# A change to a kernel

A Trainium2 kernel in raw Bass. Each change is traced through the code before it is run; then its result is given, and at the end why.

## The inputs

From the reference program:

~~~python
D_MODEL = 1024
BATCH = 1
SEQ = 256
DEPTH = 1
DEC_BATCH = 8
DEC_SEQ = 1
PAST_LEN = 2048
PAGE_SIZE = 128
A_WIDTH = D_MODEL // 2
A_HEADS = 8
A_HEAD_DIM = A_WIDTH // A_HEADS
B_WIDTH = D_MODEL - A_WIDTH
B_GROUPS = 8
MIX_WIDTH = A_WIDTH + B_WIDTH
IN_WIDTH = 2 * A_WIDTH + 3 * B_WIDTH
CHUNK = 128
CONV_W = 3
N_MEM = 256
X_HEADS = 4
X_HEAD_DIM = D_MODEL // X_HEADS
N_EXPERTS = 32
TOP_K = 4
D_EXPERT = D_MODEL
SWIGLU_LIMIT = 7.0
SWIGLU_ALPHA = 1.702
MOE_BLOCK = 128
EPS = 1e-5
kernel_name = "hybrid_spatialgate_shortconv_memxattn_moe_step"
_drawn_inputs = setup_inputs
def setup_inputs(seed: int = 0) -> dict:
    key = jax.random.key(seed)
    ks = jax.random.split(key, 32)
    f32 = jnp.float32
    nrm = lambda k, shape, s: jax.random.normal(k, shape, f32) * s
    gain = lambda k, shape: 1.0 + 0.05 * jax.random.normal(k, shape, f32)
    return {
        "x_prompt": nrm(ks[0], (BATCH, SEQ, D_MODEL), 1.0),
        "x_sample": nrm(ks[1], (DEC_BATCH, DEC_SEQ, D_MODEL), 1.0),
        "mem_prompt": nrm(ks[2], (BATCH, N_MEM, D_MODEL), 1.0),
        "cache_mem_k": nrm(ks[3], (DEPTH, DEC_BATCH, N_MEM, X_HEADS, X_HEAD_DIM), 1.0),
        "cache_mem_v": nrm(ks[4], (DEPTH, DEC_BATCH, N_MEM, X_HEADS, X_HEAD_DIM), 1.0),
        "state_conv": nrm(ks[5], (DEPTH, DEC_BATCH, CONV_W - 1, B_WIDTH), 1.0),
        "g_mix": gain(ks[6], (DEPTH, D_MODEL)),
        "w_in": nrm(ks[7], (DEPTH, D_MODEL, IN_WIDTH), D_MODEL ** -0.5),
        "g_v": gain(ks[8], (DEPTH, A_HEADS, A_HEAD_DIM)),
        "w_spatial": nrm(ks[9], (DEPTH, A_HEADS, CHUNK, CHUNK), CHUNK ** -0.5),
        "b_spatial": gain(ks[10], (DEPTH, A_HEADS, CHUNK)),
        "w_conv": nrm(ks[11], (DEPTH, CONV_W, B_WIDTH), CONV_W ** -0.5),
        "w_out": nrm(ks[12], (DEPTH, MIX_WIDTH, D_MODEL), MIX_WIDTH ** -0.5),
        "g_xattn": gain(ks[13], (DEPTH, D_MODEL)),
        "g_mem": gain(ks[14], (DEPTH, D_MODEL)),
        "w_q": nrm(ks[15], (DEPTH, D_MODEL, D_MODEL), D_MODEL ** -0.5),
        "w_k": nrm(ks[16], (DEPTH, D_MODEL, D_MODEL), D_MODEL ** -0.5),
        "w_v": nrm(ks[17], (DEPTH, D_MODEL, D_MODEL), D_MODEL ** -0.5),
        "w_xo": nrm(ks[18], (DEPTH, D_MODEL, D_MODEL), D_MODEL ** -0.5),
        "g_moe": gain(ks[19], (DEPTH, D_MODEL)),
        "w_router": nrm(ks[20], (DEPTH, D_MODEL, N_EXPERTS), D_MODEL ** -0.5),
        "b_router": nrm(ks[21], (DEPTH, N_EXPERTS), 0.01),
        "w_gate_up": nrm(ks[22], (DEPTH, N_EXPERTS, D_MODEL, 2 * D_EXPERT), D_MODEL ** -0.5),
        "b_gate_up": nrm(ks[23], (DEPTH, N_EXPERTS, 2 * D_EXPERT), 0.02),
        "w_down": nrm(ks[24], (DEPTH, N_EXPERTS, D_EXPERT, D_MODEL), D_EXPERT ** -0.5),
        "b_down": nrm(ks[25], (DEPTH, N_EXPERTS, D_MODEL), 0.02),
        "g_final": gain(ks[26], (D_MODEL,)),
    }
def setup_inputs(seed=0):
    import zlib
    import numpy as np
    out = dict(_drawn_inputs(seed))
    spreads = {}
    factors = {'g_xattn': 4.064, 'b_gate_up': 6.075, 'b_down': 7.036, 'b_router': 3.082}
    for name, (base, spread) in spreads.items():
        noise = np.random.default_rng([zlib.crc32(name.encode()), seed]).standard_normal(out[name].shape)
        drawn = base * np.exp(spread * noise) if base else spread * noise
        out[name] = __import__('jax').numpy.asarray(drawn.astype(out[name].dtype))
    for name, factor in factors.items():
        out[name] = (out[name] * factor).astype(out[name].dtype)
    return out
~~~

## The kernel

This version passes the check below. Parts that the changes do not touch are left out, as marked.

~~~python
from contextlib import ExitStack
import numpy as np
import concourse.bass as bass
from concourse import mybir
from concourse.alu_op_type import AluOpType as ALU
ACT = mybir.ActivationFunctionType
F32 = mybir.dt.float32
I32 = mybir.dt.int32
AX = mybir.AxisListType
P = 128
D = 1024
KT = D // P
NP_ = 256
NS = 8
T = NP_ + NS
TT = 3
NMEM = 256
HEADS = 4
NE = 32
TOPK = 4
SLOTS = 64
RING = 12
SLOT = 2048
UNITS = 6
RING_UNITS = 8
STEP_AT = [4, 10, 16, 22]
ROWS_GU = 2
ROWS_DN = 4
EPS = 1e-5
LIMIT = 7.0
ALPHA = 1.702
PARAM_WIDTH = [("g_mix", 8), ("g_xattn", 8), ("g_mem", 8), ("g_moe", 8), ("g_final", 8), ("g_v", 4),
               ("w_conv", 12), ("w00", 4), ("state", 64), ("b_sp", 512), ("router", 256), ("b_router", 32),
               ("b_gu", 512)]
PARAM_AT = {}
# ... lines 36 to 39 left out
NPARAM = _at
NGAIN = PARAM_AT["g_v"][0]
IN_CHUNKS = [2, 3, 0, 1, 4, 5, 8, 9, 6, 7]
FRONT_CHUNKS = ([("w_k", c) for c in range(4)] + [("w_v", c) for c in range(4)]
# ... lines 44 to 46 left out
NF = len(FRONT_CHUNKS)
CHUNK_AT = {key: n for n, key in enumerate(FRONT_CHUNKS)}
FIRST_PARTS = [(0, 2), (2, 4), (4, 8)]
GROUPS = ([("k", 0), ("k", 1), ("k", 2), "mem_ssq"] + [("k", m) for m in range(3, 8)]
          + [("v", 0, t) for t in range(2)] + ["ssq0"] + [("v", c, t) for c in range(1, 4) for t in range(2)]
          + [("in", m) for m in range(4, 8)] + [("in", m) for m in range(4)]
          + [("vssq", m) for m in range(4)] + [("in", m) for m in range(8, 12)]
          + [("vtok", c) for c in range(2)] + [("in", m) for m in range(16, 20)]
          + [("sg", m) for m in range(4)] + [("in", m) for m in range(12, 16)]
          + [("out", m) for m in range(8)] + [("q", 0), "ssq1"] + [("q", m) for m in range(1, 8)]
          + [("s", t, h) for t in range(2) for h in range(2)] + ["sS"] + [("pT", h) for h in range(4)]
          + [("o", m) for m in range(4)] + ["pST"] + [("o", m) for m in range(4, 8)] + ["oS", "oST"] + [("xo", m) for m in range(8)]
          + ["lg", "ssq2", "lgT"] + [("htok", n) for n in range(6)] + ["rank", ("ga", 0), "free0", "free1", "gT"] + [("ga", n) for n in range(1, 4)])
G = {name: n for n, name in enumerate(GROUPS)}
NG = len(GROUPS)
CONSTS = 10
Y_PARTS = [(0, 2), (2, 4), (4, 6), (6, 7), (7, 8)]
def build(nc, x_t, mem_t, w_k, w_v, w_in, w_out, w_q, w_xo, kc, vc, w_gu, w_dn, params, ws_t,
          b_down, y_t, mk_t, mv, conv_p, conv_s, chunk_v):
    front_dram = {"w_k": w_k, "w_v": w_v, "w_in": w_in, "w_out": w_out, "w_q": w_q, "w_xo": w_xo,
                  "kc": kc, "vc": vc}
    with ExitStack() as ctx:
        def sb(name, shape, dt=F32):
            return ctx.enter_context(nc.sbuf_tensor(name, shape, dt))
        def sem(name):
            return ctx.enter_context(nc.semaphore(name))
        ring = sb("ring", [P, RING, SLOT])
        resid = sb("resid", [P, KT, T])
        par = sb("par", [P, NPARAM])
        ones = sb("ones", [P, P])
        ident = sb("ident", [P, P])
        before = sb("before", [P, P])
        blocks = sb("blocks", [P, P])
        slot_i = sb("slot_i", [P, SLOTS], I32)
        slot_no = sb("slot_no", [P, SLOTS])
        limit_i = sb("limit_i", [P, 4], I32)
        limits = sb("limits", [P, 4])
# ... lines 84 to 90 left out
        gate = sb("gate", [P, TT, NE])
        iters = sb("iters", [1, 2], I32)
        arena = sb("arena", [P, 22200])
        def view(at, *shape):
            n = int(np.prod(shape))
            v = arena[:, at:at + n]
            if len(shape) == 2:
                v = v.rearrange("p (a b) -> p a b", a=shape[0])
            elif len(shape) == 3:
                v = v.rearrange("p (a b c) -> p a b c", a=shape[0], b=shape[1])
            elif len(shape) == 4:
                v = v.rearrange("p (a b c d) -> p a b c d", a=shape[0], b=shape[1], c=shape[2])
            return v
# ... lines 104 to 170 left out
        xg = [view(at, KT, 2 * SLOTS), view(h_at, KT, 2 * SLOTS)]
        assert at + D <= h_at
        gu_sb = view(h_at + D, D)
# ... lines 174 to 181 left out
        ps = ctx.enter_context(nc.psum_tensor("ps", [P, 8, 512], F32))
        def bank(name):
            return ps[:, G[name] % 8, :]
        def par_of(name):
            a, b = PARAM_AT[name]
            return par[:, a:b]
# ... lines 188 to 199 left out
        unit_landed = [sem(f"unit_landed{n}") for n in range(RING_UNITS)]
# ... lines 201 to 206 left out
        grp = sem("grp")
        emptied = sem("emptied")
# ... lines 209 to 241 left out
        gate_ready = sem("gate_ready")
# ... lines 243 to 249 left out
        rank_cut = sem("rank_cut")
        w_used = sem("w_used")
        gu_done = sem("gu_done")
        gu_copied = sem("gu_copied")
        t_done = sem("t_done")
        t_read = sem("t_read")
# ... lines 256 to 260 left out
        d_done = sem("d_done")
        y_left = sem("y_left")
        y_right = sem("y_right")
        side_filled = sem("side_filled")
        side_copied = sem("side_copied")
        c_filled = sem("c_filled")
        c_added = sem("c_added")
        final_ssq = sem("final_ssq")
        y_done = sem("y_done")
        rstd_spread = sem("rstd_spread")
        ga_filled = sem("ga_filled")
        ga_copied = sem("ga_copied")
        half_used = sem("half_used")
        half_landed = sem("half_landed")
        last_landed = sem("last_landed")
        block = ctx.enter_context(nc.Block())
        def front_free(eng, n):
            kind, c = FRONT_CHUNKS[n]
            if kind == "kc" and c < NS - 1:
                eng.wait_ge(kc_used, c + 1)
            elif kind == "vc" and c < NS - 1:
                eng.wait_ge(vc_used, c + 1)
            else:
                last = {"w_k": ("k", 2 * c + 1), "w_v": ("v", c, 1), "w_in": ("in", 2 * c + 1),
                        "w_out": ("out", 2 * c + 1), "w_q": ("q", 2 * c + 1), "w_xo": ("xo", 2 * c + 1),
                        "kc": "sS", "vc": "oS"}[kind]
                eng.wait_ge(grp, G[last] + 1)
        def unit_buffer(n):
            if n < 2:
                return arena[:, unit_at[n]:unit_at[n] + 2 * SLOT]
            s = (NF + 2 * (n - 2)) % RING
            return ring[:, s:s + 2, :].rearrange("p a n -> p (a n)")
        def columns(t, first):
            pairs = t[:].rearrange("p a (q c) -> p a q c", c=2)
            return pairs[:, :, bass.ds(first, 1), :].rearrange("p a q c -> p a (q c)")
        def hot(t):
            return t[:].rearrange("p a (e s) -> p a e s", e=2)
        @block.sync
        def _(sp):
            for part, (k, k_end) in enumerate(FIRST_PARTS):
                sp.dma_start(mem_raw[:, k:k_end, :], mem_t[:, k:k_end, :]).then_inc(mem_in[part], 16)
                sp.dma_start(ring[:, 0, 256 * k:256 * k_end], w_k[0, :, 256 * k:256 * k_end]).then_inc(
                    landed[0] if part == 2 else part_landed[part], 16)
            for n, (kind, c) in enumerate(FRONT_CHUNKS):
# ... lines 305 to 310 left out
                sp.dma_start(ring[:, n % RING, :], front_dram[kind][c]).then_inc(landed[n % RING], 16)
            def gate_up(expert, number, u):
                n = number % RING_UNITS
                rows = w_gu[bass.ds(expert, 1), 2 * u:2 * u + 2].rearrange("a k p n -> (a k p) n")
                src = rows.rearrange("(p j) n -> p (j n)", j=ROWS_GU)
                sp.dma_start(unit_buffer(n), src).then_inc(unit_landed[n], 16)
            def down_rows(expert, u):
                rows = w_dn[bass.ds(expert, 1), 4 * u:4 * u + 4].rearrange("a k p n -> (a k p) n")
                return rows.rearrange("(p j) n -> p (j n)", j=ROWS_DN)
            def down(expert, number, u):
                n = number % RING_UNITS
                sp.dma_start(unit_buffer(n), down_rows(expert, u)).then_inc(unit_landed[n], 16)
            def first_units(n):
                if n == 0:
                    sp.wait_ge(grp, G["sS"] + 1)
                    sp.wait_ge(mix_stored, 48)
                elif n == 1:
                    sp.wait_ge(grp, G[("o", 7)] + 1)
                    sp.wait_ge(kv_stored, 32)
                else:
                    front_free(sp, NF - RING + 2 * (n - 2))
                    front_free(sp, NF - RING + 2 * (n - 2) + 1)
                gate_up(n // 4, n, n % 4)
            def unit_free(e, n):
                if n == 0:
                    sp.wait_ge(w_used, e * 4 - 1)
                elif n == 1:
                    sp.wait_ge(d_done, e - 1)
                elif n == 5:
                    sp.wait_ge(gu_done, e + 1)
                else:
                    sp.wait_ge(w_used, e * 4 + n - 2)
            def step(e, i, expert, next_expert):
                for n in range(UNITS):
                    unit_free(e, n)
                    if n < 4:
                        gate_up(next_expert, STEP_AT[i] + n, n)
                    else:
                        down(expert, STEP_AT[i] + n, n - 4)
            for n in range(RING_UNITS):
                first_units(n)
            sp.wait_ge(half_used, 1)
            sp.dma_start(unit_buffer(0)[:, 0:SLOT], down_rows(0, 0)[:, 0:SLOT]).then_inc(half_landed, 16)
            sp.wait_ge(w_used, 1)
            sp.dma_start(unit_buffer(0)[:, SLOT:2 * SLOT], down_rows(0, 0)[:, SLOT:2 * SLOT]).then_inc(unit_landed[0], 16)
            sp.wait_ge(w_used, 2)
            down(0, RING_UNITS + 1, 1)
            sp.wait_ge(w_used, 3)
            gate_up(2, STEP_AT[1], 0)
            sp.wait_ge(gu_done, 1)
            gate_up(2, STEP_AT[1] + 1, 1)
            for n in range(2, UNITS):
                unit_free(1, n)
                if n < 4:
                    gate_up(2, STEP_AT[1] + n, n)
                else:
                    down(1, STEP_AT[1] + n, n - 4)
            for e in range(2, 4):
                step(e, e, e, e + 1)
            with sp.Fori(1, NE // 4 - 1) as turn:
                for i in range(4):
                    step(turn * 4 + i, i, turn * 4 + i, turn * 4 + i + 1)
            for i in range(3):
                step(NE - 4 + i, i, NE - 4 + i, NE - 3 + i)
            sp.wait_ge(iters_ready, 2)
            end = sp.value_load(iters[0:1, 0:1], min_val=8, max_val=40)
            turns = sp.value_load(iters[0:1, 1:2], min_val=7, max_val=39)
            with sp.If(end > 8):
                with sp.Fori(1, end >> 3) as again:
                    step(again * NE - 1, 3, NE - 1, 0)
                    with sp.Fori(0, NE // 4 - 1) as turn:
                        for i in range(4):
                            step(again * NE + turn * 4 + i, i, turn * 4 + i, turn * 4 + i + 1)
                    for i in range(3):
                        step(again * NE + NE - 4 + i, i, NE - 4 + i, NE - 3 + i)
            sp.wait_ge(w_used, turns * 16 + 11)
            down(NE - 1, STEP_AT[3], 0)
            sp.wait_ge(d_done, turns * 4 + 2)
            n = (STEP_AT[3] + 1) % RING_UNITS
            for part in range(2):
                sp.dma_start(unit_buffer(n)[:, SLOT * part:SLOT * part + SLOT],
                             down_rows(NE - 1, 1)[:, SLOT * part:SLOT * part + SLOT]).then_inc(
                                 last_landed if part else unit_landed[n], 16)
            for m, m_end in Y_PARTS:
# ... lines 395 to 400 left out
        def _(pool):
            counts = {}
            def step(ins, s=pool_step):
                counts[s.name] = counts.get(s.name, 0) + 1
                ins.then_inc(s, 1)
                pool.wait_ge(s, counts[s.name])
# ... lines 407 to 441 left out
            step(nc.gpsimd.memset(y_hot[:, 1, :], 0.0), late_zero)
            def build_w(first, number):
                nc.gpsimd.tensor_tensor(hot(w_hot), hot(p_hot), columns(gate, first).unsqueeze(3).to_broadcast([P, TT, 2, SLOTS]),
                                        ALU.mult).then_inc(w_built, 1)
                pool.wait_ge(w_built, number)
                nc.gpsimd.tensor_tensor(columns(rank, first), columns(rank, first),
                                        sixty4[:].unsqueeze(1).to_broadcast([P, TT, 2]), ALU.subtract).then_inc(rank_cut, 1)
                pool.wait_ge(rank_cut, number)
            pool.wait_ge(gate_ready, 1)
            pool.wait_ge(p_built, 1)
            build_w(0, 1)
            pool.wait_ge(ga_filled, 4)
            pool.wait_ge(iters_ready, 2)
            end = pool.value_load(iters[0:1, 0:1], min_val=8, max_val=40)
            with pool.Fori(0, end) as it:
                for part in range(2):
                    pair = it * 2 + part
                    first = (pair + 1) & 15
                    pool.wait_ge(side_filled, pair * 3 + 1 + 1)
                    pool.wait_ge(p_built, pair + 2)
                    build_w(first, pair + 2)
        @block.scalar
        def _(act):
            for credit in (y_left, side_copied):
                act.sem_inc(credit, 1)
            act.dma_start(par[:, 0:NGAIN], params[:, 0:NGAIN]).then_inc(gains_in, 16)
            def emptied_by(name):
                act.wait_ge(emptied, G[name] + 1)
            def root(name, v, mean_of=D):
                act.wait_ge(grp, G[name] + 1)
                ins = nc.scalar.activation(v, bank(name)[:, 0:v.shape[-1]], ACT.Sqrt, bias=eps[:], scale=1.0 / mean_of)
                ins.then_inc(std_ready, 1)
            for half in range(2):
                if half == 0:
                    act.wait_ge(mem_in[0], 16)
                act.wait_ge(mem_in[1 + half], 16)
                nc.scalar.activation(sq[:, 4 * half:4 * half + 4, 0:NMEM], mem_raw[:, 4 * half:4 * half + 4, :],
                                     ACT.Square).then_inc(sq_ready, 1)
            act.wait_ge(const_ready, CONSTS)
# ... lines 481 to 489 left out
            for q in range(ROWS_DN):
                rows = par_of("b_gu")[width * q:width * q + width, :].rearrange("p (j n) -> p j n", j=ROWS_DN)
                act.dma_start(rows, b_split[:, q].rearrange("p e b -> p (e b)")).then_inc(bias_in, 16)
            emptied_by(("k", 7))
            act.dma_start(mk_t, k_fm[:]).then_inc(kv_stored, 16)
# ... lines 495 to 538 left out
            for n in range(6):
                rows = P if n < 4 else NS
                act.wait_ge(grp, G[("htok", n)] + 1)
                nc.scalar.activation(h_tok[n // 2][0:rows, 512 * (n % 2):512 * (n % 2) + 512], bank(("htok", n))[0:rows],
                                     ACT.Copy, scale=rstd_tok[0:rows, n // 2:n // 2 + 1]).then_inc(tok_copied, 1)
            act.wait_ge(ex_in, 1)
            nc.scalar.activation(ex[:], ex[:], ACT.Exp).then_inc(ex_out, 1)
# ... lines 546 to 549 left out
            turns = act.value_load(iters[0:1, 1:2], min_val=7, max_val=39)
            act.wait_ge(emptied, NG)
            def copy_gate_up():
                nc.scalar.activation(gu_sb.rearrange("p (a b) -> p a b", a=2), ps[:, 0:2, :], ACT.Copy).then_inc(gu_copied, 1)
            def copy_gathered(tile, half):
                nc.scalar.activation(xg[tile][:, 4 * half:4 * half + 4, :], ps[:, 5, :].rearrange("p (a b) -> p a b", a=4),
                                     ACT.Copy).then_inc(side_copied, 1)
            def sigmoid(e):
                act.wait_ge(g_ready, e + 1)
                nc.scalar.activation(sig[:], tb[:, :, 0:SLOTS], ACT.Sigmoid, scale=ALPHA).then_inc(sig_ready, 1)
            def four_experts(it, final):
                for i in range(4):
                    e, pair, nxt = it * 4 + i, it * 2 + i // 2, 1 - i // 2
                    pos = pair * 3 + 2 * (i % 2)
                    if i % 2 == 0:
                        act.wait_ge(side_filled, pos + 2)
                        nc.scalar.activation(g_hot[:, i // 2, :], ps[:, 5, 0:T], ACT.Copy).then_inc(side_copied, 1)
                        pos = pos + 1
                    if not (final and i == 3):
                        sigmoid(e)
                    if not (final and i >= 2):
                        if i % 2:
                            act.wait_ge(side_filled, pos + 2)
                            copy_gathered(nxt, 1)
                        act.wait_ge(gu_done, e + 2)
                        act.wait_ge(t_done, e + 1)
                        copy_gate_up()
                        if i % 2 == 0:
                            act.wait_ge(side_filled, pos + 2)
                            copy_gathered(nxt, 0)
                    if final and i == 2:
                        act.wait_ge(gu_done, e + 2)
                        act.wait_ge(t_done, e + 1)
                        copy_gate_up()
                        sigmoid(e + 1)
                    act.wait_ge(d_done, e + 1)
                    row = SLOTS * (i % 2)
                    nc.scalar.activation(y_hot[row:row + 64, i // 2, 0:512], ps[0:64, 4, :], ACT.Copy).then_inc(y_left, 1)
            act.wait_ge(gu_done, 1)
            copy_gate_up()
            with act.Fori(0, turns) as it:
                four_experts(it, False)
            four_experts(turns, True)
            nc.scalar.activation(warm[:], eps[:], ACT.Sqrt)
            for m in range(KT):
                act.wait_ge(c_added, end * 16 + m + 2)
                nc.scalar.activation(h_fm[:, m, :], resid[:, m, :], ACT.Square).then_inc(sq_ready, 1)
            act.wait_ge(final_ssq, 1)
            nc.scalar.activation(rstd[:, 0, 0:T // 4], ps[:, 0, 0:T // 4], ACT.Sqrt, bias=eps[:],
                                 scale=1.0 / D).then_inc(std_ready, 1)
        @block.vector
        def _(dve):
            for credit in (t_read, c_added, y_right):
                dve.sem_inc(credit, 1)
            TTN, TS, STT = nc.vector.tensor_tensor, nc.vector.tensor_scalar, nc.vector.scalar_tensor_tensor
            copy = nc.vector.tensor_copy
            steps = [0]
            def link(ins):
                steps[0] += 1
                ins.then_inc(dve_step, 1)
                dve.wait_ge(dve_step, steps[0])
            def filled(name, width=512):
                dve.wait_ge(grp, G[name] + 1)
                return bank(name)[:, 0:width]
            def bc(v, axis, shape):
                return v.unsqueeze(axis).to_broadcast(shape)
            def add_squares(src, m, first_square):
                if m == 0:
                    return
                dve.wait_ge(sq_ready, first_square + m)
                a = src[:, 0, :] if m == 1 else ssum[:, 0:T]
                ins = TTN(ssum[:, 0:T], a, src[:, m, :], ALU.add)
                if m < KT - 1:
                    link(ins)
                else:
                    ins.then_inc(sum_ready, 1)
            def inverse(n, v):
                dve.wait_ge(std_ready, n)
                nc.vector.reciprocal(v, v).then_inc(rstd_ready, 1)
                dve.wait_ge(rstd_ready, n)
            def build_p(pair):
                slots = slot_no[:].unsqueeze(1).unsqueeze(1).to_broadcast([P, TT, 2, SLOTS])
                ranks = columns(rank, pair).unsqueeze(3).to_broadcast([P, TT, 2, SLOTS])
                TTN(hot(p_hot), slots, ranks, ALU.is_equal).then_inc(p_built, 1)
# ... lines 634 to 644 left out
            def mem_key(m):
                TTN(k_fm[:, m, :], filled(("k", m), NMEM), rstd[:, 0, 0:NMEM], ALU.mult).then_inc(emptied, 2 if m == 3 else 1)
# ... lines 647 to 660 left out
            def projected(m, n=1):
                TTN(proj[:, m, :], filled(("in", m), T), rstd[:, n, :], ALU.mult).then_inc(emptied, 1)
# ... lines 663 to 725 left out
            def normalise(n):
                dve.wait_ge(s_exp, n + 1)
                link(nc.vector.reciprocal(att_s[:, 2 * n:2 * n + 2], att_s[:, 2 * n:2 * n + 2]))
                for hh in range(2):
                    v = probs[:, n // 2, 2 * (n % 2) + hh, :]
                    TS(v, v, att_s[:, 2 * n + hh:2 * n + hh + 1], None, ALU.mult).then_inc(
                        emptied if hh else dve_step, 1)
                steps[0] += 1
# ... lines 734 to 760 left out
            copy(o_s[:], filled("oS", NMEM)).then_inc(emptied, 1)
            nc.vector.tensor_reduce(fold[:], ident.rearrange("p (h c) -> p c h", h=4), AX.X, ALU.add).then_inc(fold_ready, 1)
            b = filled("oST", 256).rearrange("p (k h c) -> p h k c", k=2, h=HEADS)
            o_heads = o_fm.rearrange("p (h k) t -> p h k t", h=HEADS)
# ... lines 765 to 812 left out
            for t in range(TT):
                TTN(hot(p_hot)[:, t], slot_no[:].unsqueeze(1).to_broadcast([P, 2, SLOTS]),
                    rank[:, t, 0:2].unsqueeze(2).to_broadcast([P, 2, SLOTS]), ALU.is_equal).then_inc(first_p if t < 2 else p_built, 1)
            nc.vector.tensor_reduce(cmax, b[:, 96:128], AX.X, ALU.max).then_inc(emptied, 7)
            dve.wait_ge(emptied, G["rank"] + 1)
# ... lines 818 to 825 left out
            link(nc.vector.reciprocal(gsum, gsum))
            TTN(gate[:], ex[:], bc(gsum, 2, [P, TT, NE]), ALU.mult).then_inc(gate_ready, 1)
            dve.wait_ge(late_zero, 3)
            for n in range(4):
                dve.wait_ge(ga_filled, n + 1)
                ins = copy(xg[0][:, 2 * n:2 * n + 2, :], bank(("ga", n))[:, 0:256].rearrange("p (a b) -> p a b", a=2))
                ins.then_inc(ga_copied if n < 3 else emptied, 1 if n < 3 else 3)
                if n == 1:
                    copy(g_hot[0:NE, 1, :], filled("gT", T)[0:NE]).then_inc(emptied, 4)
            dve.wait_ge(emptied, NG)
            def combine(n, m):
                dve.wait_ge(c_filled, n + 1)
                TTN(resid[:, m, :], resid[:, m, :], ps[:, 6 + m % 2, 0:T], ALU.add).then_inc(c_added, 1)
            dve.wait_ge(iters_ready, 2)
            end = dve.value_load(iters[0:1, 0:1], min_val=8, max_val=40)
            turns = dve.value_load(iters[0:1, 1:2], min_val=7, max_val=39)
            def swiglu(e, expert, buffer):
# ... lines 843 to 846 left out
                for h in range(2):
                    bias = b_tiles[:, :, bass.ds(expert, 1), h, :].rearrange("p m a b -> p (a b) m")
                    TTN(both[:, :, h, :].rearrange("p (b m) s -> p b m s", b=2),
                        turned[:, :, h, :].rearrange("p (b m) s -> p b m s", b=2),
                        bc(bias, 3, [P, 2, ROWS_DN, SLOTS]), ALU.add).then_inc(t_read, 1)
                    dve.wait_ge(t_read, e * 2 + 2 + h)
                    if h == 0:
# ... lines 854 to 862 left out
            def combine_four(e, i):
                dve.wait_ge(c_added, e * 4 + 1)
                for r in range(4):
                    combine(e * 4 + r, 4 * (i % 2) + r)
            def four_experts(it, final):
                for i in range(4):
                    e, pair, expert0 = it * 4 + i, it * 2 + i // 2, (it & 7) * 4
                    if i % 2 == 0:
                        dve.wait_ge(side_filled, pair * 3 + 1)
                        dve.wait_ge(rank_cut, pair + 1)
                        build_p((pair + 1) & 15)
                    if not (final and i == 3):
                        swiglu(e, expert0 + i, i % 2)
                        combine_four(e, i)
                    if final and i == 2:
                        combine_four(e + 1, i + 1)
                        swiglu(e + 1, expert0 + i + 1, 1)
                    dve.wait_ge(d_done, e + 1)
                    row = SLOTS * (i % 2)
                    copy(y_hot[row:row + 64, i // 2, 512:1024], ps[64:128, 4, :]).then_inc(y_right, 1)
            with dve.Fori(0, turns) as it:
                four_experts(it, False)
            four_experts(turns, True)
            dve.wait_ge(c_added, end * 16 + 1)
            for m in range(KT):
                dve.wait_ge(c_filled, end * 16 + m + 1)
                TTN(resid[:, m, :], resid[:, m, :], ps[:, (0, 1, 2, 3, 5, 6, 7, 4)[m], 0:T], ALU.add).then_inc(c_added, 1)
            inverse(5, rstd[:, 0, 0:T // 4])
            dve.wait_ge(c_added, end * 16 + 8 + 1)
# ... lines 892 to 897 left out
        def _(pe):
# ... lines 899 to 901 left out
            def keep_busy(b, n):
                for _ in range(n):
                    mm(b[:, 0:P], ones[:], ones[:], start=True, stop=True)
            def begin(name):
                if G[name] >= 8:
                    before_it = GROUPS[G[name] - 8]
                    if before_it[0] == "htok":
                        pe.wait_ge(tok_copied, before_it[1] + 1)
                    else:
                        pe.wait_ge(emptied, G[name] - 7)
                return bank(name)
            def chunk(key):
                n = CHUNK_AT[key]
                pe.wait_ge(landed[n % RING], 16 * (n // RING + 1))
                return ring[:, n % RING, :]
            def sum_squares(name, n, width, token_tiles=0):
                b = begin(name)
                pe.wait_ge(sum_ready, n)
                if width:
                    last = mm(b[:, 0:width], ones[:], ssum[:, 0:width], start=True, stop=True)
                for t in range(token_tiles):
                    last = mm(b[:, width + t:width + t + 1], ssum[:, P * t:P * t + P], ones[:, 0:1], start=True, stop=True)
                last.then_inc(grp, 1)
            def project(kind, m, source, c=None, ready=None):
                w = chunk((kind, m // 2)).rearrange("p (k n) -> p k n", k=KT)
                b = begin((kind if c is None else c, m))
                src = source(0)
                width = src.shape[-1]
                for k in range(KT):
                    if ready is not None:
                        pe.wait_ge(ready[0], ready[1] + k + 1)
                    last = mm(b[:, 0:width], w[:, k, P * (m % 2):P * (m % 2) + P], source(k),
                              start=(k == 0), stop=(k == KT - 1))
                last.then_inc(grp, 1)
# ... lines 936 to 938 left out
            for part, (k_first, k_end) in enumerate(FIRST_PARTS):
                pe.wait_ge(landed[0] if part == 2 else part_landed[part], 16)
                for m in range(2):
                    for k in range(k_first, k_end):
# ... lines 943 to 962 left out
            def gained(k):
                return h_fm[:, k, :]
            for m in (4, 5, 6, 7, 0, 1, 2, 3):
                project("w_in", m, gained, "in")
            for m in range(4):
                b = begin(("vssq", m))
                pe.wait_ge(v_sq, m + 1)
                mm(b[:, 0:T], blocks[:], sq[:, m, :], start=True, stop=True).then_inc(grp, 1)
            for m in range(8, 12):
                project("w_in", m, gained, "in")
# ... lines 973 to 992 left out
            def mixed(k):
                return proj[:, k if k < 4 else 8 + k, :]
# ... lines 995 to 1086 left out
            for s in range(TT):
                later = gt[:, s:s + 1, :].to_broadcast([P, TT - s, NE])
                last = mm(b[:, NE * (s + 1):128].rearrange("p (a e) -> p a e", e=NE), ones[:], later,
                          start=False, stop=(s == TT - 1))
            last.then_inc(grp, 1)
            def gather(b, n, parts=range(4), begun=False):
                for at, part in enumerate(parts):
                    first = 512 * n + 256 * (part // ROWS_GU) + part % ROWS_GU
                    for t in range(TT):
                        if begun and part == 0:
                            pe.wait_ge(p_built if t == 2 else first_p, 1 if t == 2 else t + 1)
                        last = mm(b[:, P * at:P * at + P], h_tok[t][:, first:first + ROWS_GU * (P - 1) + 1:ROWS_GU], p_hot[:, t, :],
                                  start=(t == 0), stop=(t == TT - 1))
                return last
            pe.wait_ge(late_zero, 3)
            pe.wait_ge(tok_copied, 6)
            b = begin(("ga", 0))
            keep_busy(b, 2)
            gather(b, 0, range(2), begun=True).then_inc(ga_filled, 1)
            gather(begin(("ga", 1)), 0, range(2, 4)).then_inc(ga_filled, 1)
            pe.wait_ge(iters_ready, 2)
            end = pe.value_load(iters[0:1, 0:1], min_val=8, max_val=40)
            turns = pe.value_load(iters[0:1, 1:2], min_val=7, max_val=39)
            b = begin("gT")
            pe.wait_ge(gate_ready, 1)
            for t in range(TT):
                last = turn(b[0:NE, P * t:P * t + P], gate[:, t, :], ident[:])
            last.then_inc(grp, 4)
            def combine(n, r, m, pair):
                if r == 0:
                    pe.wait_ge(c_added, n + 1)
                elif r >= 2:
                    pe.wait_ge(c_added, n + r - 1 + 1)
                mm(ps[:, 6 + m % 2, 0:T], y_hot[:, pair, P * m:P * m + P], g_hot[:, pair, :],
                   start=True, stop=True).then_inc(c_filled, 1)
            def gate_up_unit(w, u, tile, half):
                for k in (2 * u, 2 * u + 1):
                    for n in range(2):
                        for h in range(2):
                            at = SLOT * (k % 2) + D * h + 512 * n
                            last = mm(ps[64 * h:64 * h + 64, n, :], tile[:, k, SLOTS * half:SLOTS * half + SLOTS],
                                      w[:, at:at + 512], start=(k == 0), stop=(k == KT - 1))
                    yield last
            def turn_gate_up(e):
                pe.wait_ge(gu_copied, e + 1)
                pe.wait_ge(t_read, e * 2 + 1)
                for f in range(KT):
                    first = P * ROWS_DN * (f // ROWS_DN) + f % ROWS_DN
                    last = turn(ps[:, 2 + f // 4, P * (f % 4):P * (f % 4) + P],
                                gu_sb[:, first:first + ROWS_DN * (P - 1) + 1:ROWS_DN], ident[:])
                last.then_inc(t_done, 1)
            for u in range(4):
                if u >= 2:
                    gather(begin(("ga", u)), 1, range(2 * u - 4, 2 * u - 2)).then_inc(ga_filled, 1)
                if u == 3:
                    pe.wait_ge(emptied, NG)
                if u < 3:
                    pe.wait_ge(ga_copied, u + 1)
                pe.wait_ge(unit_landed[u], 16)
                first, second = gate_up_unit(unit_buffer(u), u, xg[0], 0)
                if u == 0:
                    first.then_inc(half_used, 1)
                second.then_inc(w_used if u < 3 else gu_done, 1)
            pe.wait_ge(bdn_in, 16)
            def four_experts(it, final):
                for i in range(4):
                    e, twin = it * 4 + i, it * 2 + i // 2
                    def unit(n):
                        number = STEP_AT[i] + n
                        pe.wait_ge(unit_landed[number % RING_UNITS], it * 48 + 16 * (number // RING_UNITS + 1))
                        return unit_buffer(number % RING_UNITS)
                    pos = twin * 3 + 2 * (i % 2)
                    if i % 2 == 0:
                        pe.wait_ge(side_copied, pos + 1)
                        pe.wait_ge(w_built, twin + 1)
                        for t in range(TT):
                            width = P if t < 2 else NS
                            last = turn(ps[:, 5, P * t:P * t + width], w_hot[0:width, t, :],
                                        ident[0:width, 0:width])
                        last.then_inc(side_filled, 1)
                        pos = pos + 1
                    def gather_half():
                        pe.wait_ge(side_copied, pos + 1)
                        pe.wait_ge(p_built, twin + 2)
                        gather(ps[:, 5, :], i % 2).then_inc(side_filled, 1)
                    def combine_two(e, i, r):
                        if i % 2 == 0 and r == 0:
                            pe.wait_ge(y_left, e + 1)
                            pe.wait_ge(y_right, e + 1)
                        for n in (r, r + 1):
                            combine(e * 4, n, 4 * (i % 2) + n, 1 - i // 2)
                    if not (final and i == 3):
                        pe.wait_ge(gu_copied, e + 1)
                        for u in range(4):
                            if i % 2 and u % 2 == 0:
                                pe.wait_ge(side_copied, twin * 3 + 3 + u // 2)
                            *_, last = gate_up_unit(unit(u), u, xg[((i + 1) // 2) % 2], (i + 1) % 2)
                            last.then_inc(w_used if u < 3 else gu_done, 1)
                            if u == 0:
                                turn_gate_up(e)
                                if i % 2:
                                    gather_half()
                            elif u == 1:
                                combine_two(e, i, 0)
                            elif u == 2:
                                combine_two(e, i, 2)
                        if i % 2 == 0 and not (final and i == 2):
                            gather_half()
                    if final and i == 2:
                        for r in (0, 2):
                            combine_two(e + 1, i + 1, r)
                        turn_gate_up(e + 1)
                    pe.wait_ge(hid_ready, e + 1)
                    pe.wait_ge(y_left, e + 1)
                    pe.wait_ge(y_right, e + 1)
                    if i == 0:
                        pe.wait_ge(half_landed, 16)
                    for u in range(2):
                        w = unit(u if final and i == 3 else 4 + u)
                        for k in range(4 * u, 4 * u + 4):
                            if final and i == 3 and k == 6:
                                pe.wait_ge(last_landed, 16)
                            for h in range(2):
                                at = D * (k % 4) + 512 * h
                                last = mm(ps[64 * h:64 * h + 64, 4, :], hid[i % 2][:, k, :], w[:, at:at + 512],
                                          start=(k == 0), stop=(k == KT - 1))
                        last.then_inc(d_done if u else w_used, 1)
            with pe.Fori(0, turns) as it:
                four_experts(it, False)
            four_experts(turns, True)
            pe.wait_ge(y_left, end * 4 + 1)
            pe.wait_ge(y_right, end * 4 + 1)
            pe.wait_ge(c_added, end * 16 + 1)
            pe.wait_ge(side_copied, turns * 6 + 5)
            for m in range(KT):
                mm(ps[:, (0, 1, 2, 3, 5, 6, 7, 4)[m], 0:T], y_hot[:, 1, P * m:P * m + P], g_hot[:, 1, :],
                   start=True, stop=True).then_inc(c_filled, 1)
            width = T // 4
            for m in range(KT):
                pe.wait_ge(sq_ready, 20 + m)
                for q in range(4):
                    last = mm(ps[32 * q:32 * q + 32, 0, 0:width], ones[:, 0:32], h_fm[:, m, width * q:width * q + width],
                              start=(m == 0), stop=(m == KT - 1), tile_position=(0, 32 * q))
            last.then_inc(final_ssq, 1)
            pe.wait_ge(rstd_ready, 5)
            for q in range(4):
                last = mm(ps[:, 1 + q, 0:width], ones[32 * q:32 * q + 1, :],
                          rstd[32 * q:32 * q + 1, 0, 0:width], start=True, stop=True, tile_position=(32 * q, 0))
            last.then_inc(rstd_spread, 1)
def feature_major(a):
    return np.ascontiguousarray(a.reshape(a.shape[0], -1, P).transpose(2, 1, 0))
def weight_chunks(w):
    k, n = w.shape[0] // P, w.shape[1] // 256
    return np.ascontiguousarray(w.reshape(k, P, n, 256).transpose(2, 1, 0, 3)).reshape(n, P, k * 256)
def kernel(**inputs):
# ... lines 1242 to 1273 left out
    for name, v in arrays.items():
        given[f"in_{name}"] = np.ascontiguousarray(v)
        args.append(nc.dram_tensor(f"in_{name}", v.shape, F32, kind="ExternalInput").ap())
    for name, shape in outs.items():
        args.append(nc.dram_tensor(f"out_{name}", shape, F32, kind="ExternalOutput").ap())
# ... lines 1279 to 1290 left out
~~~

## The check

Each version is built for the chip and then run in the instruction-level simulator with its race detector on. The run must end, and the outputs must be finite and agree with the reference within bounds. A version can fail by a data race, a semaphore race, a deadlock, NaN or inf, wrong values, a read of memory that it has not written, or a refusal by the build. The simulator fills memory that was never written with NaN and refuses most reads of bytes that still belong to an earlier tile.

## Change 1, to the kernel above

~~~diff
--- before.py
+++ after.py
@@ -60,6 +60,7 @@
 G = {name: n for n, name in enumerate(GROUPS)}
 NG = len(GROUPS)
 CONSTS = 10
+FIRST_BANK = 6
 Y_PARTS = [(0, 2), (2, 4), (4, 6), (6, 7), (7, 8)]
 def build(nc, x_t, mem_t, w_k, w_v, w_in, w_out, w_q, w_xo, kc, vc, w_gu, w_dn, params, ws_t,
           b_down, y_t, mk_t, mv, conv_p, conv_s, chunk_v):
@@ -271,7 +272,8 @@
         ga_filled = sem("ga_filled")
         ga_copied = sem("ga_copied")
         half_used = sem("half_used")
-        half_landed = sem("half_landed")
+        half_landed = [sem(f"half_landed{n}") for n in range(RING_UNITS)]
+        first_copied = sem("first_copied")
         last_landed = sem("last_landed")
         block = ctx.enter_context(nc.Block())
         def front_free(eng, n):
@@ -349,22 +351,24 @@
                         down(expert, STEP_AT[i] + n, n - 4)
             for n in range(RING_UNITS):
                 first_units(n)
-            sp.wait_ge(half_used, 1)
-            sp.dma_start(unit_buffer(0)[:, 0:SLOT], down_rows(0, 0)[:, 0:SLOT]).then_inc(half_landed, 16)
-            sp.wait_ge(w_used, 1)
-            sp.dma_start(unit_buffer(0)[:, SLOT:2 * SLOT], down_rows(0, 0)[:, SLOT:2 * SLOT]).then_inc(unit_landed[0], 16)
-            sp.wait_ge(w_used, 2)
-            down(0, RING_UNITS + 1, 1)
-            sp.wait_ge(w_used, 3)
-            gate_up(2, STEP_AT[1], 0)
-            sp.wait_ge(gu_done, 1)
-            gate_up(2, STEP_AT[1] + 1, 1)
-            for n in range(2, UNITS):
-                unit_free(1, n)
-                if n < 4:
-                    gate_up(2, STEP_AT[1] + n, n)
-                else:
-                    down(1, STEP_AT[1] + n, n - 4)
+            def rows_of(number):
+                if number < 10:
+                    return down_rows(0, number - 8)
+                if number < 14:
+                    rows = w_gu[2, 2 * (number - 10):2 * (number - 10) + 2].rearrange("k p n -> (k p) n")
+                    return rows.rearrange("(p j) n -> p (j n)", j=ROWS_GU)
+                return down_rows(1, number - 14)
+            for n in range(RING_UNITS):
+                for part in range(2):
+                    if part == 0:
+                        sp.wait_ge(half_used, n + 1)
+                    elif n % 4 == 3:
+                        sp.wait_ge(gu_done, n // 4 + 1)
+                    else:
+                        sp.wait_ge(w_used, n - n // 4 + 1)
+                    half = slice(SLOT * part, SLOT * part + SLOT)
+                    sp.dma_start(unit_buffer(n)[:, half], rows_of(RING_UNITS + n)[:, half]).then_inc(
+                        unit_landed[n] if part else half_landed[n], 16)
             for e in range(2, 4):
                 step(e, e, e, e + 1)
             with sp.Fori(1, NE // 4 - 1) as turn:
@@ -462,7 +466,7 @@
                     build_w(first, pair + 2)
         @block.scalar
         def _(act):
-            for credit in (y_left, side_copied):
+            for credit in (gu_copied, y_left, side_copied):
                 act.sem_inc(credit, 1)
             act.dma_start(par[:, 0:NGAIN], params[:, 0:NGAIN]).then_inc(gains_in, 16)
             def emptied_by(name):
@@ -586,7 +590,8 @@
                     row = SLOTS * (i % 2)
                     nc.scalar.activation(y_hot[row:row + 64, i // 2, 0:512], ps[0:64, 4, :], ACT.Copy).then_inc(y_left, 1)
             act.wait_ge(gu_done, 1)
-            copy_gate_up()
+            nc.scalar.activation(gu_sb.rearrange("p (a b) -> p a b", a=2), ps[:, FIRST_BANK:FIRST_BANK + 2, :],
+                                 ACT.Copy).then_inc(first_copied, 1)
             with act.Fori(0, turns) as it:
                 four_experts(it, False)
             four_experts(turns, True)
@@ -1107,11 +1112,6 @@
             pe.wait_ge(iters_ready, 2)
             end = pe.value_load(iters[0:1, 0:1], min_val=8, max_val=40)
             turns = pe.value_load(iters[0:1, 1:2], min_val=7, max_val=39)
-            b = begin("gT")
-            pe.wait_ge(gate_ready, 1)
-            for t in range(TT):
-                last = turn(b[0:NE, P * t:P * t + P], gate[:, t, :], ident[:])
-            last.then_inc(grp, 4)
             def combine(n, r, m, pair):
                 if r == 0:
                     pe.wait_ge(c_added, n + 1)
@@ -1119,15 +1119,16 @@
                     pe.wait_ge(c_added, n + r - 1 + 1)
                 mm(ps[:, 6 + m % 2, 0:T], y_hot[:, pair, P * m:P * m + P], g_hot[:, pair, :],
                    start=True, stop=True).then_inc(c_filled, 1)
-            def gate_up_unit(w, u, tile, half):
+            def gate_up_unit(w, u, tile, half, bank=0):
                 for k in (2 * u, 2 * u + 1):
                     for n in range(2):
                         for h in range(2):
                             at = SLOT * (k % 2) + D * h + 512 * n
-                            last = mm(ps[64 * h:64 * h + 64, n, :], tile[:, k, SLOTS * half:SLOTS * half + SLOTS],
+                            last = mm(ps[64 * h:64 * h + 64, bank + n, :], tile[:, k, SLOTS * half:SLOTS * half + SLOTS],
                                       w[:, at:at + 512], start=(k == 0), stop=(k == KT - 1))
                     yield last
             def turn_gate_up(e):
+                pe.wait_ge(first_copied, 1)
                 pe.wait_ge(gu_copied, e + 1)
                 pe.wait_ge(t_read, e * 2 + 1)
                 for f in range(KT):
@@ -1135,24 +1136,33 @@
                     last = turn(ps[:, 2 + f // 4, P * (f % 4):P * (f % 4) + P],
                                 gu_sb[:, first:first + ROWS_DN * (P - 1) + 1:ROWS_DN], ident[:])
                 last.then_inc(t_done, 1)
+            def turn_gates():
+                b = begin("gT")
+                pe.wait_ge(gate_ready, 1)
+                for t in range(TT):
+                    last = turn(b[0:NE, P * t:P * t + P], gate[:, t, :], ident[:])
+                last.then_inc(grp, 4)
             for u in range(4):
-                if u >= 2:
-                    gather(begin(("ga", u)), 1, range(2 * u - 4, 2 * u - 2)).then_inc(ga_filled, 1)
-                if u == 3:
-                    pe.wait_ge(emptied, NG)
                 if u < 3:
                     pe.wait_ge(ga_copied, u + 1)
+                else:
+                    pe.wait_ge(emptied, NG)
                 pe.wait_ge(unit_landed[u], 16)
-                first, second = gate_up_unit(unit_buffer(u), u, xg[0], 0)
-                if u == 0:
-                    first.then_inc(half_used, 1)
-                second.then_inc(w_used if u < 3 else gu_done, 1)
+                halves = gate_up_unit(unit_buffer(u), u, xg[0], 0, FIRST_BANK)
+                next(halves).then_inc(half_used, 1)
+                if u == 1:
+                    turn_gates()
+                if u in (1, 2):
+                    gather(begin(("ga", u + 1)), 1, range(2 * u - 2, 2 * u)).then_inc(ga_filled, 1)
+                next(halves).then_inc(w_used if u < 3 else gu_done, 1)
             pe.wait_ge(bdn_in, 16)
             def four_experts(it, final):
                 for i in range(4):
                     e, twin = it * 4 + i, it * 2 + i // 2
                     def unit(n):
                         number = STEP_AT[i] + n
+                        if RING_UNITS <= number < 2 * RING_UNITS:
+                            pe.wait_ge(half_landed[number % RING_UNITS], 16)
                         pe.wait_ge(unit_landed[number % RING_UNITS], it * 48 + 16 * (number // RING_UNITS + 1))
                         return unit_buffer(number % RING_UNITS)
                     pos = twin * 3 + 2 * (i % 2)
@@ -1180,7 +1190,9 @@
                         for u in range(4):
                             if i % 2 and u % 2 == 0:
                                 pe.wait_ge(side_copied, twin * 3 + 3 + u // 2)
-                            *_, last = gate_up_unit(unit(u), u, xg[((i + 1) // 2) % 2], (i + 1) % 2)
+                            first, last = gate_up_unit(unit(u), u, xg[((i + 1) // 2) % 2], (i + 1) % 2)
+                            if i == 0:
+                                first.then_inc(half_used, 1)
                             last.then_inc(w_used if u < 3 else gu_done, 1)
                             if u == 0:
                                 turn_gate_up(e)
@@ -1190,8 +1202,6 @@
                                 combine_two(e, i, 0)
                             elif u == 2:
                                 combine_two(e, i, 2)
-                        if i % 2 == 0 and not (final and i == 2):
-                            gather_half()
                     if final and i == 2:
                         for r in (0, 2):
                             combine_two(e + 1, i + 1, r)
@@ -1199,8 +1209,6 @@
                     pe.wait_ge(hid_ready, e + 1)
                     pe.wait_ge(y_left, e + 1)
                     pe.wait_ge(y_right, e + 1)
-                    if i == 0:
-                        pe.wait_ge(half_landed, 16)
                     for u in range(2):
                         w = unit(u if final and i == 3 else 4 + u)
                         for k in range(4 * u, 4 * u + 4):
@@ -1211,6 +1219,8 @@
                                 last = mm(ps[64 * h:64 * h + 64, 4, :], hid[i % 2][:, k, :], w[:, at:at + 512],
                                           start=(k == 0), stop=(k == KT - 1))
                         last.then_inc(d_done if u else w_used, 1)
+                        if u == 0 and i % 2 == 0 and not (final and i == 2):
+                            gather_half()
             with pe.Fori(0, turns) as it:
                 four_experts(it, False)
             four_experts(turns, True)
~~~

### Trace

1. The hunks in order.
 - `FIRST_BANK = 6` is added.
 - `half_landed` becomes eight semaphores and `first_copied` is new.
 - SP: the loads of units 8 to 15 become 16 half-buffer DMAs, with new waits on `half_used`, `w_used` and `gu_done`.
 - ACT: `gu_copied` gets a credit of 1; the first copy reads banks 6 and 7 and increments `first_copied`.
 - PE: the gT transposes become `turn_gates()`, called at u=1. `gate_up_unit` gets a bank argument. `turn_gate_up` waits on `first_copied`.
 - PE prologue: gathers ga2 and ga3 move into units 1 and 2, between the halves.
 - PE loop: `unit` waits on `half_landed`; at i=0 `first` increments `half_used`; the even-i `gather_half` moves behind the first down unit, and the old `half_landed` wait goes.

2. Bank numbers. Counting `GROUPS`: lg is 93, lgT 95, htok 96 to 101, rank 102, ga0 103, free0 104, free1 105, gT 106, ga1 to ga3 107 to 109, NG 110. Modulo 8: rank is bank 6, ga0 bank 7, free0 and free1 banks 0 and 1, gT bank 2, ga1 to ga3 banks 3, 4, 5. So the first expert now accumulates in the banks of rank and ga0.

3. Are banks 6 and 7 empty at u=0? PE executes `pe.wait_ge(ga_copied, u + 1)`, value 1. DVE increments that on the copy out of bank 7. Before that copy DVE passes `dve.wait_ge(emptied, G["rank"] + 1)`, met by the `cmax` reduction of the rank results with its increment of 7 (96 to 103). The printed readers of both banks are therefore behind PE's wait. Lines 818 to 825 are left out; the increment of 7 marks rank as emptied before them. `keep_busy` on bank 7 precedes ga0's gather on PE's own queue.

4. Does the interleaving disturb an accumulation? Between the halves of u=1 go gT (bank 2) and ga2 (bank 4); in u=2, ga3 (bank 5). The Trainium skill's PSUM page says a `first_mm` matmul clears bits only within its own bank and written quadrants. Banks 6 and 7 keep their bits, and the h=0 and h=1 groups lie in separate quadrants. `next(halves)` twice issues k=2u and then k=2u+1, so all eight k run from u=0 to u=3.

5. Prologue order, as a possible cycle. DVE copies ga0, ga1, then gT, then ga2, ga3.
 - u=0 needs `ga_copied` 1; ga0 and ga1 are already gathered.
 - u=1 needs 2, which comes before DVE blocks on gT. PE then issues gT: `grp` goes from 103 to 107, which is the `G["gT"] + 1` that DVE awaits. ga2 uses `range(0, 2)`.
 - u=2 needs `ga_copied` 3, from ga2; then ga3 uses `range(2, 4)`.
 - u=3 needs `emptied` 110: 103, plus 4 at gT, plus 3 at ga3.
 `begin` for gT and ga1 to ga3 looks back to htok 2 to 5, and PE has passed `tok_copied` 6. Each pair of xg rows k is copied before the unit that reads it. The chain runs through.

6. First copy and the credit. ACT waits `gu_done` 1, reads `ps[:, 6:8, :]`, a legal [P, 2, 512] read, and writes `gu_sb`. At e=0 PE passes `gu_copied >= 1` on the credit alone and writes banks 0 and 1. Who last read those? htok 0 and 1, copied by ACT, covered by `tok_copied` 6. So expert 1 may overlap ACT's copy: different banks.
 Does anything reach `gu_sb` too early? `turn_gate_up(0)` waits `first_copied` 1 before its transposes. The loop's copy at e=0 waits `t_done` 1, so it cannot overwrite first; it lifts `gu_copied` to 2, which e=1 needs. All increments of `gu_copied` come from ACT, credit first, so no wait has two candidate increments.

7. Combines write banks 6 and 7 too. The first is `combine_two` at u=1 of e=0, issued after `turn_gate_up(0)` at u=0, which holds PE until `first_copied`. The read of 6 and 7 has ended by then. Banks 2 and 3 (turns), 4 (down) and 5 (side) are covered by `emptied` 110 at u=3.

8. SP's halves. Buffer n holds unit n and receives unit 8+n.
 - n=0: `half_used` 1, then `w_used` 1. n=2: 3 and 3. n=3: 4, then `gu_done` 1.
 - n=4: `half_used` 5, then `w_used` 4-1+1=4, the first unit of loop e=0. n=6: 7 and 6. n=7: 8 and `gu_done` 2.
 PE produces `w_used` 1 to 3 in the prologue and 4 to 6 in e=0, and `half_used` 5 to 8 at i=0 of turn 0. The first half of the buffer is what k=2u reads (`SLOT * (k % 2)` is 0), so overwriting it behind `first` is sound; the Trainium skill's TensorE page says matmuls complete in program order. Later turns only raise `half_used` further, past every wait.

9. Contents and landing. `rows_of` gives 8 and 9 as expert 0's down, 10 to 13 as expert 2's gate-up, 14 and 15 as expert 1's down, matching `STEP_AT` 4 and 10. Indexing `w_gu[2, ...]` leaves (k p n), giving [128, 4096] in `gate_up`'s row order. Each second half takes `unit_landed[n]` from 16 to 32, the value `16 * (1 + 1)` that `unit` awaits at it=0; the first half has its own semaphore, so no increments mix. Unit 8 in the first down now gets both waits through `unit(4)`, which covers the removed wait. Step(2) overwrites buffer 0 behind `w_used` 7 and buffer 2 behind 8, both after PE has passed both landing waits. The final turn's 22 and 23 lie outside the half range.

10. The moved `gather_half` at even i: can PE wait on `hid_ready` while ACT waits for the gather? ACT does `g_hot`, `sigmoid(e)`, `copy_gate_up`, then waits `side_filled`. Sigmoid precedes that wait, so the printed part of swiglu's supply does not depend on the gather; the inside of swiglu is partly left out. PE then runs down u=0, the gather, down u=1, which gives `d_done` for ACT's next wait. The gather's own needs, `side_copied` twin*3+2 and `p_built` twin+2, come from ACT's `g_hot` copy and DVE's `build_p`, both at the start of i. PE at the next odd i waits `side_copied` twin*3+3, met by ACT's copy of this gather.

11. Does the count of `side_filled` still fit? ACT's first wait is twin*3+2 for the transpose, and the next is +3. That fits a starting credit of 1, whose line is among those left out; order and number of increments (transpose, even gather, odd gather) are unchanged. `build_p` of the next pair still comes after all three. The destination `xg[nxt]` was last read by an earlier gate-up on PE, so the later copy cannot collide. In the last turn the gather is skipped at i=2 as before, and the total turns*6+5 holds.

12. Resources: eight more semaphores, no new SBUF or PSUM. The printed lists do not approach the 256 on the core, of which some are reserved. The `bank` parameter hides the helper only inside `gate_up_unit`, which does not call it.

13. Weighing. The riskiest new access is the first expert's accumulation in banks 6 and 7, before `emptied` reaches 110; `ga_copied` 1 opens it and `first_copied` closes it against the combines. The half-buffer reloads are closed by `half_used` and the paired landing waits. No fault was found; the remaining doubt is in left-out lines. The forecast is a pass.

Verdict before the run: it passes the check (chance of passing: 88 in 100).

### Result

The version passed the check. It also gave the right result on a Trainium2 chip.

## Why change 1 passed

A near version failed with a semaphore race:

~~~text
SemaphoreRace: PE (I-3601) waits for semaphore $120 unit_landed0 >= 48, which can be met by SP (I-171) (incremented it to 48) and also by SP (I-173) (incremented it to 64): on hardware the wait may pass after either.
~~~

From that version to this one:

~~~diff
--- before.py
+++ after.py
@@ -273,4 +273,5 @@
         ga_copied = sem("ga_copied")
         half_used = sem("half_used")
+        half_landed = [sem(f"half_landed{n}") for n in range(RING_UNITS)]
         first_copied = sem("first_copied")
         last_landed = sem("last_landed")
@@ -350,6 +351,4 @@
                         down(expert, STEP_AT[i] + n, n - 4)
             for n in range(RING_UNITS):
-                sp.sem_inc(unit_landed[n], 16)
-            for n in range(RING_UNITS):
                 first_units(n)
             def rows_of(number):
@@ -369,5 +368,6 @@
                         sp.wait_ge(w_used, n - n // 4 + 1)
                     half = slice(SLOT * part, SLOT * part + SLOT)
-                    sp.dma_start(unit_buffer(n)[:, half], rows_of(RING_UNITS + n)[:, half]).then_inc(unit_landed[n], 16)
+                    sp.dma_start(unit_buffer(n)[:, half], rows_of(RING_UNITS + n)[:, half]).then_inc(
+                        unit_landed[n] if part else half_landed[n], 16)
             for e in range(2, 4):
                 step(e, e, e, e + 1)
@@ -1148,5 +1148,5 @@
                 else:
                     pe.wait_ge(emptied, NG)
-                pe.wait_ge(unit_landed[u], 32)
+                pe.wait_ge(unit_landed[u], 16)
                 halves = gate_up_unit(unit_buffer(u), u, xg[0], 0, FIRST_BANK)
                 next(halves).then_inc(half_used, 1)
@@ -1162,5 +1162,7 @@
                     def unit(n):
                         number = STEP_AT[i] + n
-                        pe.wait_ge(unit_landed[number % RING_UNITS], it * 48 + 16 * (number // RING_UNITS + 2))
+                        if RING_UNITS <= number < 2 * RING_UNITS:
+                            pe.wait_ge(half_landed[number % RING_UNITS], 16)
+                        pe.wait_ge(unit_landed[number % RING_UNITS], it * 48 + 16 * (number // RING_UNITS + 1))
                         return unit_buffer(number % RING_UNITS)
                     pos = twin * 3 + 2 * (i % 2)
~~~

The tightest place is the reload of each ring buffer in two halves. Both half DMAs for buffer n can be in flight together, and the Trainium skill's DMA page says that DMAs sharing one semaphore can meet a wait with each other's partial completions, and it asks for one semaphore per in-flight slot. A wait on a shared semaphore that counts both halves would also be safe.

The line that holds is `unit_landed[n] if part else half_landed[n], 16)`: the first half has its own semaphore, and `unit_landed[n]` rises by 16 per reload. PE awaits both, `half_landed[...]` at 16 and `unit_landed[...]` at `it * 48 + 16 * (number // RING_UNITS + 1)`, which is 32 for units 8 to 15 at `it` 0.

The near version put both halves on `unit_landed[n]` and raised the count by a `sem_inc` of 16. Unit 0 then brought the semaphore to 32, and the two halves of unit 8 to 48 and 64. PE's two wait formulas there gave 32 for prologue unit 0 and 48 for unit 8. The message names the latter: `unit_landed0 >= 48`, met by the increment to 48 or the one to 64. That wait asks for one half's worth while two are outstanding. The rule comes from the message and the DMA page together, and they agree.

The trace in hindsight. The forecast was right. Step 9 decided it: the first half "has its own semaphore, so no increments mix", with `unit_landed[n]` going from 16 to 32; the near version's message confirms that this is the point at risk. Step 8 adds that each half is reloaded only behind `half_used` or `w_used`/`gu_done`.

The group numbers recount: gT 106, `emptied` 103 to 107 to 110, and the `w_used` values 4, 6, 7 and 8.

Step 10 rested on the partly omitted `swiglu`, step 11 on an unprinted starting credit for `side_filled`, and step 3 on omitted lines about rank. The pass settles those doubts for the simulator, and the chip run gave the right result.

To carry over. When one load into a buffer is split into two DMAs that can be in flight together, check that each has its own semaphore, or that the wait on a shared one counts both, and that the consumer waits for both, with every later wait value recounted.
